# A change to a kernel

A Trainium2 kernel in raw Bass for eight cores. Each change is traced through the code before it is run; then its result is given, and at the end why.

## The inputs

From the reference program:

~~~python
D_MODEL = 1024
BATCH = 1
SEQ = 256
DEPTH = 1
DEC_BATCH = 1
DEC_SEQ = 1024
PAST_LEN = 256
GRID_W = 64
N_MOD = 6
RET_HEADS = 8
RET_DK = 64
RET_DV = 64
RET_WIDTH = RET_HEADS * RET_DV
RET_QK_WIDTH = RET_HEADS * RET_DK
RET_CHUNK = 128
RWKV_HEADS = 8
RWKV_HD = 64
RWKV_WIDTH = RWKV_HEADS * RWKV_HD
LORA_W = 64
LORA_A = 64
LORA_G = 128
CONV_W = 3
PEER_HEADS = 8
N_KEYS = 128
N_EXPERTS = N_KEYS * N_KEYS
PEER_DQ = 256
PEER_TOPK = 16
PEER_BLOCK = 128
ROPE_BASE = 10000.0
NORM_EPS = 1e-6
GN_EPS = 64e-5
IN_SIZES = (RET_QK_WIDTH, RET_QK_WIDTH, RET_WIDTH, RET_WIDTH,
            RWKV_WIDTH, RWKV_WIDTH, RWKV_WIDTH, LORA_W, LORA_A, LORA_G,
            D_MODEL, D_MODEL)
IN_COLS = sum(IN_SIZES)
IN_SPLITS = tuple(sum(IN_SIZES[:i + 1]) for i in range(len(IN_SIZES) - 1))
kernel_name = 'hybrid_retention_rwkv7_peer_diffusion_step'
~~~

The reference program's inputs, by name, type and shape, before any split over the cores:

~~~text
x_prompt: float32 [1, 256, 1024]
x_sample: float32 [1, 1024, 1024]
state_ret: float32 [1, 1, 2, 8, 64, 64]
state_rwkv: float32 [1, 1, 2, 8, 64, 64]
c: float32 [1, 1024]
c_ctx: float32 [1024]
ada_w: float32 [1, 1024, 6144]
ada_b: float32 [1, 6144]
norm1_g: float32 [1, 1024]
w_in: float32 [1, 1024, 5888]
ret_decay: float32 [1, 2, 8]
ret_gn_w: float32 [1, 512]
ret_gn_b: float32 [1, 512]
rwkv_conv: float32 [1, 3, 1536]
rwkv_w0: float32 [1, 2, 512]
rwkv_w2: float32 [1, 2, 64, 512]
rwkv_a0: float32 [1, 2, 512]
rwkv_a2: float32 [1, 2, 64, 512]
rwkv_g2: float32 [1, 128, 512]
rwkv_k_k: float32 [1, 512]
rwkv_k_a: float32 [1, 512]
rwkv_r_k: float32 [1, 8, 64]
rwkv_gn_w: float32 [1, 512]
rwkv_gn_b: float32 [1, 512]
w_br_a: float32 [1, 512, 1024]
w_br_b: float32 [1, 512, 1024]
w_out: float32 [1, 1024, 1024]
norm2_g: float32 [1, 1024]
peer_wq: float32 [1, 1024, 2048]
peer_keys: float32 [1, 8, 2, 128, 128]
peer_u: float32 [1, 16384, 1024]
peer_v: float32 [1, 16384, 1024]
final_norm_g: float32 [1024]
~~~

## The kernel

This version passes the check below. Parts that the changes do not touch are left out, as marked.

~~~python
import math
from contextlib import ExitStack
import numpy as np
import concourse.bass as bass
from concourse import mybir
from concourse.alu_op_type import AluOpType as ALU
ACT = mybir.ActivationFunctionType
AX = mybir.AxisListType
F32 = mybir.dt.float32
F32R = mybir.dt.float32r
U32 = mybir.dt.uint32
P = 128
# ... lines 13 to 16 left out
H, HD = 8, 64
PAIRS = H // 2
MODS = 6
CH = 64
OWN_CH = 3
OWN = OWN_CH * CH
SLOTS = T_LAT // CH - OWN_CH + 1
FOR = SLOTS * CH
OWN_W = OWN + 2
EDGES = OWN_W + FOR
TX = EDGES + 2 * SLOTS
# ... lines 28 to 30 left out
TM = OWN // 2
FT = (SLOTS + 1) // 2
LATENT_STARTS = [0, 171, 342, 512, 684, 832]
CTX_STARTS = [0, 64]
PT = 2 * math.ceil(T_LAT / len(LATENT_STARTS) / 2)
SHIFT = OWN - PT
TP = PT // 2
NORM_EPS, GN_EPS = 1e-6, 64e-5
DECAY = math.exp(-0.5)
BASE = 8
LEVELS = [8, 16, 32]
NL = len(LEVELS)
# ... lines 43 to 49 stand in the diff
BATCH = 32
QKV_N = 256
QKV = 6
N_KEYS = 128
TOPK = 16
LANES = [slice(0, HD), slice(HD, P)]
LANE = 2 * TOPK
TOK = P // LANE
GROUP = BATCH // TOK
def linker(eng, sem):
    count = [0]
    def link(ins, behind=0):
        count[0] += 1
        ins.then_inc(sem, 1)
        if count[0] > behind:
            eng.wait_ge(sem, count[0] - behind)
    return link
# ... lines 67 to 73 left out
    def sb(name, shape, dt=F32):
        return ctx.enter_context(nc.sbuf_tensor(name, shape, dt))
    def pb(name, shape, dt=F32):
        return ctx.enter_context(nc.psum_tensor(name, shape, dt))
    def sem(name):
        taken.append(nc.alloc_semaphore(name))
        return taken[-1]
# ... lines 81 to 100 left out
        mm = nc.tensor.matmul(out, a, b, start=start and n == 0, stop=stop and n == len(passes) - 1)
    return mm
def entry_and_wide(nc, d, g, hh, hl, h_own, w, out, raw, first, lent, rs, sq):
# ... lines 104 to 111 left out
    with ExitStack() as ctx:
        sb, pb, sem = opener(nc, ctx)
# ... lines 114 to 117 left out
        cT, sig = sb("en_cT", [P, KD]), sb("en_sig", [P, KD])
        mean, eps = sb("en_mean", [P, P]), sb("en_eps", [P, 1])
        inside = sb("wp_inside", [P, TX])
        wh, wl = ([sb(f"wp_w{q}{u}", [P, KD, P], F32R) for u in range(2)] for q in "hl")
        ps = [[pb(f"wp_ps{u}{n}", [P, 512]) for n in range(3)] for u in range(2)]
        cols, late = pb("en_cols", [P, 2 * KD]), pb("md_cols", [P, (MODS - 2) * KD])
        qkv = raw[:].rearrange("p (k n) -> p k n", k=KD)
        in_c, in_small, c_s, const_s, sq_s, sum_s, root_s, scaled_s, hi_s, full_s, low_s = (
            sem("en_" + n) for n in ("in_c", "in_small", "c", "const", "sq", "sum", "root", "scaled", "hi", "full", "low"))
        pe_sum_s, dve_sum_s, pool_sum_s, turned_s, mod_s, link_s, linkp_s = (
            sem("en_" + n) for n in ("pe_sum", "dve_sum", "pool_sum", "turned", "mod", "link", "linkp"))
        w_hi, w_lo, mm_done, copied, in_s, late_s, late_mod_s = (
            sem("wp_" + n) for n in ("whi", "wlo", "mm", "cp", "in", "late", "late_mod"))
# ... lines 131 to 152 left out
        with nc.Block() as block:
# ... lines 154 to 278 left out
            def _(dve):
# ... lines 280 to 329 left out
                V.tensor_tensor(first[1][:], qkv, first[0][:], ALU.subtract).then_inc(q_lo, 1)
                dve.wait_ge(late_s, PAIRS_OF)
                at = slice(2 * KD, MODS * KD)
                V.tensor_tensor(g["mod"][:, at], late[:], g["bias"][:, at], ALU.add).then_inc(late_mod_s, 1)
# ... lines 334 to 346 stand in the diff
        tiles = [(b, o, t) for b in range(QKV) for o, n in ((True, 2), (False, FT if b < 4 else 0)) for t in range(n)]
        last_of = {b: max(n for n, x in enumerate(tiles) if x[0] == b) for b in range(QKV)}
        def rows(o, t):
            return TM if o else (P if 2 * t + 2 <= SLOTS else CH)
# ... lines 351 to 356 stand in the diff
            @block.tensor
            def _(pe):
                for n, (b, o, t) in enumerate(tiles):
                    if b and tiles[n - 1][0] != b:
                        pe.wait_ge(w_lo, b)
                    if n >= NP:
                        pe.wait_ge(copied[n % 2], (n - NP) // 2 + 1)
# ... lines 364 to 368 left out
                    mm.then_inc(mm_done, 1)
# ... lines 370 to 374 left out
            def _(act):
                def split(b):
                    if b >= 2:
# ... lines 378 to 388 stand in the diff
            @block.vector
            def _(dve):
# ... lines 391 to 396 stand in the diff
                for n in range(1, len(tiles) + 1, 2):
                    if n < len(tiles):
# ... lines 399 to 443 stand in the diff
        ident = sb("r_ident", [P, P])
        pkv = [pb(f"r_pkv{r}", [P, PAIRS, P]) for r in range(2)]
        shared = [pb(f"r_shared{u}", [P, 512]) for u in range(2)]
# ... lines 447 to 486 stand in the diff
                sp.wait_ge(fin_s, 2)
                sp.dma_start(state_out, fin[:]).then_inc(states_stored, 16)
                sp.wait_ge(states_stored, 16)
            @block.scalar
            def _(act):
# ... lines 492 to 509 stand in the diff
                for r in range(2):
                    for j in range(PAIRS):
                        A(qd[:, r, j, :], pos[:, r, :], ACT.Exp, scale=lgp[:, r, j:j + 1]).then_inc(tab_s, 1)
                def decays(h):
                    act.wait_ge(in_l, 16 * len(late))
                    if h >= 2:
                        act.wait_ge(mask_u, h - 1)
                    for r in range(2):
                        A(mt[h % 2][:, r, :, :], diff[:, r, :, :], ACT.Exp, scale=lgr[0:TM, r, h:h + 1]).then_inc(mask_e, 1)
# ... lines 519 to 534 stand in the diff
                A(oT[:], po[:, :, 0:OWN], ACT.Copy).then_inc(tcp_s, 1)
            @block.tensor
            def _(pe):
                MM = nc.tensor.matmul
                for step, n in order:
                    if step == "narrow":
                        pe.wait_ge(in_w[n % NW], 16 * (n // NW + 1))
                        if n >= 2:
                            pe.wait_ge(copied, n - 1)
# ... lines 544 to 546 left out
                    if step == "turn":
                        if n == 0:
                            pe.wait_ge(in_c, 16 * len(consts))
                            pe.wait_ge(orot_s, 1)
                        t, a = divmod(n, 2)
                        if n >= 2:
                            pe.wait_ge(tcp_s, n - 1)
                        for j in range(PAIRS):
                            mm = nc.tensor.transpose(ptr[n % 2][:, j, :], rot[:, 2 * t + a, j * P:(j + 1) * P], ident[0:TM, 0:TM])
                        mm.then_inc(tr_s, 1)
                    if step == "foreign":
# ... lines 558 to 564 stand in the diff
                        e, j = n % 2, n // 2
                        pe.wait_ge(tcp_s, 4)
                        if n >= 2:
                            pe.wait_ge(pm_s, n - 1)
# ... lines 569 to 571 left out
                        mm.then_inc(sc_s, 1)
# ... lines 573 to 584 left out
                    if step == "last":
                        pe.wait_ge(ok_s, 1)
                        pe.wait_ge(edge_s, 1)
                        for r in range(2):
                            for j in range(PAIRS):
                                for t in range(2):
                                    mm = MM(pkv[r][:, j, :], ok[:, r, t, j * P:(j + 1) * P],
                                            own[:, t, 512 + j * P:512 + (j + 1) * P], start=(t == 0), stop=(t == 1))
                        mm.then_inc(kvo_s, 1)
            @block.vector
            def _(dve):
# ... lines 596 to 671 stand in the diff
                for r, part in ((0, FW), (1, BW)):
                    for e in range(2):
                        ins = TT(edge[LANES[e], part, :], edge[LANES[e], part, :], pkv[r][LANES[e], :, LANES[e]], ALU.add)
                ins.then_inc(edge_s, 1)
                for r in range(2):
                    ins = TT(ok[:, r].rearrange("p t (h c) -> p t h c", h=H),
# ... lines 678 to 690 stand in the diff
                           owd[:].unsqueeze(3).broadcast_to([P, 2, PAIRS, HD]), ALU.mult).then_inc(fin_s, 1)
                    if h + 4 < H:
                        dve.wait_ge(pm_s, h + 1)
                        mask_of(h + 4)
                dve.wait_ge(kvo_s, 1)
                dve.wait_ge(fin_s, 1)
# ... lines 697 to 699 left out
                ins.then_inc(fin_s, 1)
# ... lines 701 to 704 left out
NORM_CONSTANTS = {"c_blk": [P, P], "gn_wb": [P, 2, 2, PAIRS], "c_place": [P, 2]}
def foreign_operands(nc, d, shared, wide, fx, fv, fg, h_own, narrow, ahead):
    CUT = 8 * CH
    NW = 3
    blocks = iter(range(EARLY, NARROW))
    more = lambda n: [("narrow", next(blocks)) for _ in range(n)]
    order = [("gates", 0)] + more(2)
    for j in range(PAIRS):
        order += [("centre", j + 1)] * (j + 1 < PAIRS) + [("square", j)] + [("gates", j + 1)] * (j + 1 < PAIRS)
        order += more(1) + [("norm", j)] + more(3 if j < PAIRS - 1 else 2)
    with ExitStack() as ctx:
        sb, pb, sem = opener(nc, ctx)
        wa = sb("fo_wa", [P, SLOTS, P])
        lora, eps = sb("fo_lora", [P, FOR]), sb("fo_eps", [P, 1])
        blk, cols, tap, bias = (shared[n] for n in ("c_blk", "rw_cols", "rw_ftap", "rw_fbias"))
        reset, real = sb("fo_reset", [P, FOR]), sb("fo_real", [P, FOR])
# ... lines 721 to 728 left out
        ps = [pb(f"nf_ps{u}", [P, OWN_W]) for u in range(2)]
        (next_s, init_s, lora_s, zw_s, za_s, sw_s, a_s, sqr_s, n2_s, norm_s, u_s, e_s, done_s, link_s) = (
            sem("fo_" + x) for x in ("next", "init", "lora", "zw", "za", "sw", "a", "sqr", "n2", "norm", "u", "e", "done", "link"))
        kc_s, kept_s, kmid_s, vmid_s, reset_s, real_s, inw_s = (
            sem("fo_" + x) for x in ("kc", "kept", "kmid", "vmid", "reset", "real", "inw"))
        mm_done, copied = sem("nf_mm"), sem("nf_cp")
# ... lines 735 to 737 left out
        edge = lambda n, side: wide[:, n, EDGES + side * SLOTS:EDGES + (side + 1) * SLOTS].unsqueeze(2)
# ... lines 739 to 858 left out
                def values(j):
                    link(conv(fv[:, j, :], WV + j, j, 1, vmid_s))
                    dve.wait_ge(real_s, 16)
                    link(TT(fv[:, j, :], fv[:, j, :], real[:], ALU.mult))
                def decays(j):
                    u = j % 2
                    dve.wait_ge(sw_s, j + 1)
                    dve.wait_ge(reset_s, 16)
                    link(V.tensor_tensor_scan(cum[u][:], reset[:], sw[u][:], 0.0, ALU.mult, ALU.add))
                    c3 = slots(cum[u][:])
                    link(V.tensor_scalar(small[:], c3[:, :, CH - 1], -0.5, None, ALU.mult))
                    link(TT(c3, c3, over(small[:], [P, SLOTS, CH]), ALU.add))
                    TT(u2[u][:], cum[u][:], sw[u][:], ALU.subtract).then_inc(u_s, 1)
# ... lines 872 to 900 left out
        for at, src in side:
            ins = eng.tensor_tensor(tmp[:, :, at], src, tap[:, :, at], ALU.mult)
        link(ins)
        ins = eng.tensor_tensor(out, out, tmp, ALU.add)
# ... lines 905 to 907 left out
def own_operands(nc, shared, wide, narrow, ox, ov, og, bonus, ahead):
    with ExitStack() as ctx:
        sb, pb, sem = opener(nc, ctx)
        lora, eps, omka = sb("oo_lora", [P, OWN]), sb("oo_eps", [P, 1]), sb("oo_omka", [P, PAIRS])
        blk, cols, wa, reset = (shared[n] for n in ("c_blk", "rw_cols", "rw_wa", "c_oreset"))
        shape = [P, PAIRS, OWN]
# ... lines 914 to 926 stand in the diff
                              [(slice(0, OWN), x[:, :, 2:2 + OWN])], [col(3 * q + t) for t in range(3)])
        with nc.Block() as block:
            @block.sync
# ... lines 930 to 932 left out
            def _(pool):
                link = linker(pool, linkp_s)
                conv(nc.gpsimd, link, rc[:], tv[:], narrow[:, WR:WR + PAIRS, :], 0).then_inc(rc_s, 1)
# ... lines 936 to 938 left out
            def _(act):
# ... lines 940 to 943 left out
                def gates(r):
# ... lines 945 to 956 left out
                for r in range(2):
                    act.wait_ge(u_s, r + 1)
                    last = cum[:].rearrange("p j (c t) -> p j c t", t=CH)[:, :, :, CH - 1]
                    A(og[:, :, r, :], last, ACT.Exp, scale=-DECAY).then_inc(e_s, 1)
                    if r == 0:
                        act.wait_ge(bon_s, 1)
                    A(eR[:], (cum, u2)[r][:], ACT.Exp, scale=(-DECAY, DECAY)[r]).then_inc(e_s, 1)
                    act.wait_ge(e_s, 4 * r + 2)
                    A(u2[:], u2[:], ACT.Exp, scale=-DECAY).then_inc(e_s, 1)
                    A(cum[:], cum[:], ACT.Exp, scale=DECAY).then_inc(e_s, 1)
# ... lines 967 to 974 stand in the diff
                pe.wait_ge(lora_s, 2)
                def gates(r):
# ... lines 977 to 994 left out
            def _(dve):
# ... lines 996 to 1005 left out
                flat = lambda t: t[:].rearrange("p j t -> p (j t)")
                for r in range(2):
# ... lines 1008 to 1026 left out
                    TT(ox[:, :, r, QK, :], kd[:], eN[:], ALU.mult).then_inc(done_s, 1)
                    dve.wait_ge(done_s, r + 1)
                    if r == 0:
# ... lines 1030 to 1035 stand in the diff
        ("c_own_block", [P, CH // BASE]),
        ("c_blocks", [P, P]),
        ("c_mar", [P, 2, 2 * CH]),
# ... lines 1039 to 1045 left out
def rwkv(nc, constants, fx, fv, fg, ox, ov, og, yT, state_out, states_stored):
    U = 2 * PAIRS
    shape = [P, PAIRS, HD]
# ... lines 1049 to 1056 left out
    def prepare(g):
# ... lines 1058 to 1061 left out
        if groups[g][0] == "foreign":
            first = [[job("BA")], [("compact", g), job("KA")], [job("TV")]]
        else:
            first = [[job("BA0"), job("BA1")], [("compact", g), job("KA0")], [job("KA1"), job("TV")]]
        return first[0:2] + [first[2] + [job("low")], solve[0:2] + [job("TB")], solve[2:] + [job("TK")], []]
    carries = lambda i: [("carry", i, part) for part in ("X", "U", "S")] + ([("carry", i, "Y")] if i >= SLOTS else [])
    steps = sum(prepare(0), [])
    early = [("prepare", 1, name) for name in ("BA", "KA")]
    for step, row in zip(early, (4, BASE - 1)):
# ... lines 1071 to 1077 left out
        ahead = [[step for step in gap if step not in early] for gap in prepare(g + 1)]
# ... lines 1079 to 1087 left out
        sb, pb, sem = opener(nc, ctx)
        own_row, own_block, blocks, mar, lev, first, keep, cap, none, init, ident = constants.values()
# ... lines 1090 to 1101 left out
        edge, fin = sb("rw_edge", [P, U, HD]), sb("rw_fin", [P, U, HD])
        part, begin2 = fin[:].rearrange("p (r j) c -> p r j c", r=2), fin[:, 0:PAIRS, :]
# ... lines 1104 to 1107 left out
        pxu, ps = pb("rw_pxu", [P, U, CH]), pb("rw_ps", [P, U, CH])
# ... lines 1109 to 1486 left out
    shape = [P, PAIRS, OWN]
    with ExitStack() as ctx:
        sb, pb, sem = opener(nc, ctx)
# ... lines 1490 to 1493 left out
        ps = [pb(f"gn_ps{u}", [P, PAIRS, 256]) for u in range(2)]
        pg = pb("gn_pg", [P, PAIRS, 256])
        in_s, next_s, eps_s, sum_s, dev_s, sq_s, var_s, root_s, gate_s, out_s, link_s, linkp_s = (
            sem("gn_" + x) for x in ("in", "next", "eps", "sum", "dev", "sq", "var", "root", "gate", "out", "link", "linkp"))
# ... lines 1498 to 1559 left out
        sb, pb, sem = opener(nc, ctx)
        merged, t1 = sb("mg_m", [P, KD, PT]), [sb(f"mg_t{u}", [P, 2, OWN]) for u in range(2)]
        ps = [pb(f"mg_ps{u}", [P, 2, OWN]) for u in range(2)]
        po = [pb(f"mg_po{u}", [P, PT]) for u in range(2)]
# ... lines 1564 to 1567 left out
        in_x, mm_s, t_s, m_s, omm_s, out_s, next_s, link_s = (
            sem("mg_" + x) for x in ("in_x", "mm", "t", "m", "omm", "out", "next", "link"))
# ... lines 1570 to 1660 left out
def peer(nc, d, constants, w, g, h2, x1, store, stored):
# ... lines 1662 to 1665 left out
    CHUNKS = -(-TP // TOK)
    TPX = CHUNKS * TOK
# ... lines 1668 to 1673 left out
    rows = lambda n: LANE * min(TOK, TP - n % CHUNKS * TOK)
# ... lines 1675 to 1679 left out
        sb, pb, sem = opener(nc, ctx)
        keys, iota, ident, diag = constants.values()
        qT = [sb(f"ps_qT{u}", [P, PT]) for u in range(2)]
        sc = sb("ps_sc", [TP, H, 2, 2, N_KEYS])
# ... lines 1684 to 1687 left out
        top, pos = sb("ps_top", [TP, 2, TOPK]), sb("ps_pos", [TP, 2, TOPK], U32)
# ... lines 1689 to 1699 left out
        lane, mask = sb("pe_lane", [P, TOK]), sb("pe_mask", [P, GROUP, BATCH])
# ... lines 1701 to 1705 left out
        one = sb("pe_one", [TP, TPX, LANE], F32R)
# ... lines 1707 to 1721 left out
        flat = lambda x: x[:].rearrange("p h c a b -> p (h c a) b")
# ... lines 1723 to 2043 left out
def program(nc, d, out):
    blocks = lambda tensors, name: [(t[:], d[name][n]) for n, t in enumerate(tensors)]
    load = lambda tensors: [(t[:], d[name]) for name, t in tensors.items()]
    with ExitStack() as left:
        sb = lambda ctx, name, shape, dt=F32, side="left": ctx.enter_context(nc.sbuf_tensor(name, shape, dt, side=side))
        states_stored, y_stored = (nc.alloc_semaphore(n) for n in ("states_stored", "y_stored"))
# ... lines 2050 to 2053 left out
        g["one"] = sb(left, "one", [P, 1])
        h_own = sb(left, "h_own", [P, KD, OWN_W])
        x1 = h_own[:, :, 0:PT]
        with ExitStack() as mixers:
            pairs = lambda name: sb(mixers, name, [P, PAIRS, OWN])
            oT, bonus = pairs("oT"), pairs("bonus")
            fg, og = sb(mixers, "fg", [P, PAIRS, SLOTS]), sb(mixers, "og", [P, PAIRS, 2, OWN_CH])
            projected = ExitStack()
            with projected:
                normed, tokens = ExitStack(), ExitStack()
                side = lambda ctx, name, shape, dt=F32: sb(ctx, name, shape, dt, "right")
                hh = side(normed, "h_hi", [P, KD, TX], F32R)
                with ExitStack() as ctx:
                    lent = [side(ctx, f"md_lent{u}", [P, KD, ADA_N]) for u in range(4)]
                hl = side(normed, "h_lo", [P, KD, TX], F32R)
                raw = side(normed, "raw", [P, KD * QKV_N])
                with ExitStack() as ctx:
                    rs, sq = side(ctx, "en_rs", [P, TX]), [side(ctx, f"en_sq{u}", [P, TX]) for u in range(2)]
                pre = [side(normed, n, [P, KD, QKV_N], F32R) for n in ("qp_first_h", "qp_first_l")]
                first = ExitStack()
                ww = [side(first, f"wp_w{u}", [P, KD, P]) for u in range(2)]
# ... lines 2075 to 2089 stand in the diff
                foreign_operands(nc, d, {**shared, **foreign}, wide, fx, fv, fg, h_own, narrow, load(window))
                ox, ov = right(operands)("ox", [P, PAIRS, 2, 4, OWN]), right(operands)("ov", [P, PAIRS, OWN])
                constants = scan_constants(right(operands))
                own_operands(nc, {**shared, **foreign, **window}, wide, narrow, ox, ov, og, bonus, load(constants))
# ... lines 2094 to 2104 left out
def chunk_masks():
    s, t = np.arange(CH)[:, None], np.arange(CH)[None, :]
    before = [s < t, s > t]
# ... lines 2108 to 2110 left out
    both = lambda m: np.ascontiguousarray(np.tile(m, (2,) + (1,) * (m.ndim - 1)).astype(np.float32))
    return {"c_mar": both(mar), "c_lev": both(lev)}
def rope(tokens, latent):
# ... lines 2114 to 2117 left out
    cos = np.repeat(np.cos(ang)[:, :, None, :], 2, axis=2).reshape(-1, HD)
# ... lines 2119 to 2123 left out
    before, after = start, seq - start - OWN
# ... lines 2125 to 2135 left out
    rows = lambda w, n: np.ascontiguousarray(w.reshape(KD, P, n, -1).transpose(2, 1, 0, 3))
# ... lines 2137 to 2178 left out
    own = np.arange(start - 1, start + OWN + 1)
# ... lines 2180 to 2183 left out
    dist, here = np.zeros((2, FT * P), np.float32), np.zeros((2, FT * P), np.float32)
    tok = np.zeros(FT * P, np.int64)
    for s, (r, tokens, real) in enumerate(slots):
        at = slice(s * CH, (s + 1) * CH)
# ... lines 2188 to 2191 left out
    foreign = np.concatenate([inside(t) for _, t, _ in slots])
    sums_on = foreign * np.concatenate([[0], foreign[:-1]]) * (np.arange(FOR) % CH != 0)
    tiles = lambda v: np.ascontiguousarray(v.reshape(2, FT, P).transpose(2, 0, 1))
    scale = np.float32(HD ** -0.5)
    fcos, fsin = rope(tok, latent)
# ... lines 2197 to 2199 left out
    first, keep, cap, none = np.zeros((2, SLOTS)), np.ones(SLOTS), np.zeros((2, SLOTS)), np.ones(2)
# ... lines 2201 to 2217 left out
        "c_fdist": tiles(dist), "c_fhere": tiles(here), "c_steps": everywhere([start, seq - start - OWN]),
# ... lines 2219 to 2229 left out
    shared = shared_inputs(a)
# ... lines 2231 to 2240 left out
        latent, _, _, given, _ = plan(c)
        y[latent][given:given + PT] = r[c]["out_y"].reshape(PT, D)
    heads = lambda s: s.reshape(2, HD, 2, PAIRS, HD).transpose(2, 3, 0, 1, 4).reshape(2, H, HD, HD)
    ends = lambda n: np.stack([heads(r[CORES - 1][n])[0], heads(r[CORES - len(CTX_STARTS)][n])[1]])
    full = lambda s: np.ascontiguousarray(s)[None, None]
    return (y[False][None], y[True][None], full(ends("out_ret")), full(ends("out_rwkv").transpose(0, 1, 3, 2)))
~~~

## The check

Each version is built for the chip and then run in the instruction-level simulator with its race detector on. The run must end, and the outputs must be finite and agree with the reference within bounds. A version can fail by a data race, a semaphore race, a deadlock, NaN or inf, wrong values, a read of memory that it has not written, or a refusal by the build. The simulator fills memory that was never written with NaN and refuses most reads of bytes that still belong to an earlier tile.

## Change 1, to the kernel above

~~~diff
--- before.py
+++ after.py
@@ -43,7 +43,7 @@
 QA, QR, QB, QK = range(4)
 FA, FB, FK = range(3)
 WR, RG, DG, GA, GB, NARROW = 0, 4, 8, 9, 17, 25
-EARLY = RG + PAIRS
+EARLY = WR + PAIRS
 WK, WV, DWDA, WIDE = 0, 4, 8, 9
 ADA_N = 256
 MERGE_NW, PEER_NW = 3, 3
@@ -334,13 +334,22 @@
                 dve.wait_ge(late_mod_s, 1)
                 V.scalar_tensor_tensor(g["gain2"][:], g["mod"][:, 4 * KD:5 * KD], 1.0, g["n2g"][:], ALU.add, ALU.mult)\
                     .then_inc(late_mod_s, 1)
-def qkv_projection(nc, hh, hl, weights, raw, first, own, fkv):
+def decay_tables(sb):
+    return {name: sb("r_" + name, shape) for name, shape in (
+        ("lgp", [P, 2, PAIRS]), ("lgr", [P, 2, H]), ("dist", [P, 2, FT]), ("here", [P, 2, FT]), ("tmp", [P, 4, 16]),
+        ("fdec", [P, 2, FT, H]), ("tail", [TM, 2, 2]), ("odec", [TM, 2, 2, H]))}
+def qkv_projection(nc, d, decay, hh, hl, weights, raw, first, own, fkv):
     NP = 4
     with ExitStack() as ctx:
         sb, pb, sem = opener(nc, ctx)
         w = raw[:].rearrange("p (k n) -> p k n", k=KD)
         wh, wl = ([half, sb(f"qp_w{x}", [P, KD, QKV_N], F32R)] for x, half in zip("hl", first))
         ps = [pb(f"qp_ps{u}", [P, QKV_N]) for u in range(NP)]
+        lgp, lgr, dist, here, tmp, fdec, tail, odec = decay.values()
+        fcos, fsin = sb("qp_fcos", [P, FT, HD]), sb("qp_fsin", [P, FT, HD // 2])
+        turn1, turn2 = (sb(f"qp_turn{u}", [P, QKV_N]) for u in range(2))
+        in_d, in_f, abs_s, one_s, log_s, arg_s, exp_s, dec_s, link_s, linka_s, keys_s = (
+            sem("qp_" + x) for x in ("in_d", "in_f", "abs", "one", "log", "arg", "exp", "dec", "link", "linka", "keys"))
         w_hi, w_lo, mm_done, zeroed = (sem("qp_" + x) for x in ("whi", "wlo", "mm", "zeroed"))
         copied = [sem(f"qp_cp{u}") for u in range(2)]
         in_w = sem("qp_in_w")
@@ -351,6 +360,10 @@
         with nc.Block() as block:
             @block.sync
             def _(sp):
+                for t, name in ((lgp, "decay_part"), (lgr, "decay_row"), (dist, "c_fdist"), (here, "c_fhere"), (tail, "c_tail")):
+                    sp.dma_start(t[:], d[name]).then_inc(in_d, 16)
+                for t, name in ((fcos, "c_fcos"), (fsin, "c_fsin")):
+                    sp.dma_start(t[:], d[name]).then_inc(in_f, 16)
                 for b in range(2, QKV):
                     sp.wait_ge(w_lo, b - 1)
                     sp.dma_start(w, weights[b]).then_inc(in_w, 16)
@@ -378,11 +391,30 @@
                         act.wait_ge(in_w, 16 * (b - 1))
                         act.wait_ge(mm_done, last_of[b - 2] + 1)
                     nc.scalar.activation(wh[b % 2][:], w, ACT.Copy).then_inc(w_hi, 1)
+                A = nc.scalar.activation
+                link = linker(act, linka_s)
+                def logs(step):
+                    if step == 0:
+                        act.wait_ge(in_d, 80)
+                        A(tmp[:, 0, 0:8], lgp[:].rearrange("p a b -> p (a b)"), ACT.Abs)
+                        link(A(tmp[:, 1, :], lgr[:].rearrange("p a b -> p (a b)"), ACT.Abs))
+                        A(tmp[:, 2, 0:8], tmp[:, 0, 0:8], ACT.Exp, scale=-1.0)
+                        A(tmp[:, 3, :], tmp[:, 1, :], ACT.Exp, scale=-1.0).then_inc(abs_s, 1)
+                    if step == 1:
+                        act.wait_ge(one_s, 2)
+                        A(tmp[:, 2, 0:8], tmp[:, 2, 0:8], ACT.Ln)
+                        A(tmp[:, 3, :], tmp[:, 3, :], ACT.Ln).then_inc(log_s, 1)
+                    if step == 2:
+                        act.wait_ge(arg_s, 1)
+                        A(odec[:], odec[:], ACT.Exp)
+                        A(fdec[:], fdec[:], ACT.Exp).then_inc(exp_s, 1)
                 split(1)
                 for n in range(0, len(tiles), 2):
                     act.wait_ge(mm_done, n + 1)
                     out, x = copy_out(n)
                     nc.scalar.activation(out, x, ACT.Copy).then_inc(copied[0], 1)
+                    if n < 6:
+                        logs(n // 2)
                     for b in range(2, QKV):
                         if n <= last_of[b - 2] < n + 2:
                             split(b)
@@ -391,6 +423,44 @@
                 def split(b):
                     dve.wait_ge(w_hi, b)
                     nc.vector.tensor_tensor(wl[b % 2][:], w, wh[b % 2][:], ALU.subtract).then_inc(w_lo, 1)
+                V = nc.vector
+                TT = V.tensor_tensor
+                link = linker(dve, link_s)
+                def logs(step):
+                    if step == 0:
+                        dve.wait_ge(abs_s, 1)
+                        V.tensor_scalar(tmp[:, 2, 0:8], tmp[:, 2, 0:8], 1.0, None, ALU.add).then_inc(one_s, 1)
+                        V.tensor_scalar(tmp[:, 3, :], tmp[:, 3, :], 1.0, None, ALU.add).then_inc(one_s, 1)
+                    if step == 1:
+                        dve.wait_ge(log_s, 1)
+                        for lg, q, n in ((lgp, 2, 8), (lgr, 3, 16)):
+                            v = lg[:].rearrange("p a b -> p (a b)")
+                            link(V.scalar_tensor_tensor(v, v, 0.0, tmp[:, q, 0:n], ALU.min, ALU.subtract))
+                        for r in range(2):
+                            ins = TT(fdec[:, r], dist[:, r, :].unsqueeze(2).broadcast_to([P, FT, H]),
+                                     lgr[:, r, :].unsqueeze(1).broadcast_to([P, FT, H]), ALU.mult)
+                            ins = TT(odec[:, r], tail[:, r, :].unsqueeze(2).broadcast_to([TM, 2, H]),
+                                     lgr[0:TM, r, :].unsqueeze(1).broadcast_to([TM, 2, H]), ALU.mult)
+                        ins.then_inc(arg_s, 1)
+                    if step == 2:
+                        dve.wait_ge(exp_s, 1)
+                        TT(fdec[:], fdec[:], here[:].unsqueeze(3).broadcast_to([P, 2, FT, H]), ALU.mult).then_inc(dec_s, 1)
+                def turn_keys(t):
+                    if t == 0:
+                        dve.wait_ge(in_f, 32)
+                        dve.wait_ge(copied[0], last_of[1] // 2 + 1)
+                        dve.wait_ge(copied[1], (last_of[1] + 1) // 2)
+                    x = fkv[:, t, 0:2 * QKV_N]
+                    v = x.rearrange("p (h s j f) -> p h s j f", h=H, s=2, j=2)
+                    heads = x.rearrange("p (h c) -> p h c", h=H)
+                    sine = fsin[:, t, :].rearrange("p (s f) -> p s f", s=2).unsqueeze(1).broadcast_to([P, H, 2, 16])
+                    each = lambda t: t[:].rearrange("p (h s f) -> p h s f", h=H, s=2)
+                    TT(each(turn1), v[:, :, :, 0, :], sine, ALU.mult)
+                    link(TT(each(turn2), v[:, :, :, 1, :], sine, ALU.mult))
+                    link(TT(heads, heads, fcos[:, t, :].unsqueeze(1).broadcast_to([P, H, HD]), ALU.mult))
+                    TT(v[:, :, :, 0, :], v[:, :, :, 0, :], each(turn2), ALU.subtract).then_inc(keys_s, 1)
+                    TT(v[:, :, :, 1, :], v[:, :, :, 1, :], each(turn1), ALU.add).then_inc(keys_s, 1)
+                    dve.wait_ge(keys_s, 2 * t + 2)
                 if SLOTS % 2:
                     nc.vector.memset(fkv[CH:P, FT - 1, :], 0.0).then_inc(zeroed, 1)
                 split(1)
@@ -399,45 +469,41 @@
                         dve.wait_ge(mm_done, n + 1)
                         out, x = copy_out(n)
                         nc.vector.tensor_copy(out, x).then_inc(copied[1], 1)
+                    if n < 6:
+                        logs(n // 2)
+                    t = (n - last_of[1]) // 2 - 1
+                    if 0 <= t < FT:
+                        turn_keys(t)
                     for b in range(2, QKV):
                         if n - 1 <= last_of[b - 2] < n + 1:
                             split(b)
-def retention(nc, d, own, fkv, oT, h_own, narrow, state_out, states_stored, ahead):
+def retention(nc, d, decay, own, fkv, oT, h_own, narrow, state_out, states_stored, ahead):
     NW = 3
     LAST_AT = 4
-    order, blocks = [], iter([("narrow", n) for n in range(EARLY)])
-    for n, before in enumerate((4, 1, 1, 1)):
-        order += [next(blocks) for _ in range(before)] + [("turn", n)]
-    order += list(blocks) + [("foreign", 0), ("foreign", 1), ("score", 0)]
+    order = [("foreign", 0), ("foreign", 1), ("narrow", 0), ("turn", 0), ("narrow", 1), ("turn", 1), ("narrow", 2), ("turn", 2),
+             ("turn", 3), ("narrow", 3), ("score", 0)]
     for h in range(H):
         order += [("score", h + 1)] * (h + 1 < H) + [("sum", h)] + [("last", 0)] * (h == LAST_AT)
     QS, KS = slice(1024, 1536), slice(0, 512)
     with ExitStack() as ctx:
         sb, pb, sem = opener(nc, ctx)
-        lgp, lgr = sb("r_lgp", [P, 2, PAIRS]), sb("r_lgr", [P, 2, H])
-        tmp = sb("r_tmp", [P, 4, 16])
-        dist = sb("r_dist", [P, 2, FT])
-        here = sb("r_here", [P, 2, FT])
+        lgp, lgr, fdec, odec = (decay[n] for n in ("lgp", "lgr", "fdec", "odec"))
         steps = sb("r_steps", [P, 2])
         pos = sb("r_pos", [P, 2, OWN])
         diff = sb("r_diff", [TM, 4, 2, OWN])
-        tail = sb("r_tail", [TM, 2, 2])
         cos, sin = sb("r_cos", [TM, 2, 2, HD]), sb("r_sin", [TM, 2, 2, HD // 2])
-        fcos, fsin = sb("r_fcos", [P, FT, HD]), sb("r_fsin", [P, FT, HD // 2])
-        fdec = sb("r_fdec", [P, 2, FT, H])
-        odec = sb("r_odec", [TM, 2, 2, H])
         r0 = sb("r_r0", [P, 2 * PAIRS, HD])
         r0d, owd = sb("r_r0d", [P, 2, PAIRS]), sb("r_owd", [P, 2, PAIRS])
         qd = sb("r_qd", [P, 2, PAIRS, OWN])
         mt = [sb(f"r_mt{u}", [TM, 2, 2, OWN]) for u in range(2)]
-        fx, fk = sb("r_fx", [P, FT, 512]), sb("r_fk", [P, FT, 512])
+        mask = [sb(f"r_mask{u}", [TM, 2, OWN]) for u in range(4)]
+        fk = [sb(f"r_fk{u}", [P, FT, 512]) for u in range(2)]
         rot = sb("r_rot", [TM, 4, 512])
         flat = lambda t: t[:].rearrange("p t c -> p (t c)")
-        ft1, ft2 = (flat(fk)[:, q * FT * 256:(q + 1) * FT * 256].rearrange("p (t c) -> p t c", t=FT) for q in range(2))
-        t1, t2 = (flat(fk)[0:TM, q * 1024:(q + 1) * 1024].rearrange("p (t c) -> p t c", t=4) for q in range(2))
-        xc = fx[0:TM, 0:4, :]
-        ok = flat(fk)[0:TM, 0:2048].rearrange("p (r t c) -> p r t c", r=2, t=2)
+        ok = flat(fk[0])[0:TM, 0:2048].rearrange("p (r t c) -> p r t c", r=2, t=2)
         qkT = sb("r_qkT", [P, 2, PAIRS, OWN])
+        spare = qkT[0:TM].rearrange("p a j t -> p (a j t)")
+        t1, t2 = ([spare[:, (2 * u + q) * 256:(2 * u + q + 1) * 256].unsqueeze(1) for u in range(2)] for q in range(2))
         qs = qd
         edge, fin = sb("r_edge", [P, 2 * PAIRS, HD]), sb("r_fin", [P, 2 * PAIRS, HD])
         pm = [sb(f"r_pm{u}", [TM, 2, OWN]) for u in range(2)]
@@ -447,40 +513,30 @@
         ptr = [b[:, 0:PAIRS * TM].rearrange("p (j t) -> p j t", j=PAIRS) for b in shared]
         psc = [b[0:TM, 0:2 * OWN].rearrange("p (t i) -> p t i", t=2) for b in shared]
         w = [sb(f"np_w{u}", [P, KD, P]) for u in range(NW)]
-        sig = sb("np_sig", [P, PAIRS, OWN_W])
-        spare = sig[0:TM].rearrange("p j t -> p (j t)")
-        both = lambda t: t.rearrange("p (t i) -> p t i", t=2)
-        mask = [sb(f"r_mask{u}", [TM, 2, OWN])[:] for u in range(2)] + [both(spare[:, u * 2 * OWN:(u + 1) * 2 * OWN]) for u in range(2)]
         ps = [pb(f"np_ps{u}", [P, OWN_W]) for u in range(2)]
-        mm_done, copied, sig_done, silu_s, masked_s = (sem("np_" + x) for x in ("mm", "cp", "sig", "silu", "masked"))
+        mm_done, copied, masked_s = (sem("np_" + x) for x in ("mm", "cp", "masked"))
         in_w = [sem(f"np_in_w{u}") for u in range(NW)]
         next_s = sem("r_next")
         om = sb("h_om", [P, 2])
         po = pb("r_po", [P, PAIRS, 256])
-        (in_c, in_e, in_f, in_l, abs_s, dec_s, lg_s, tab_s, mask_e, mask_u, link_s, fk_s, kvf_s, orot_s, tr_s, tcp_s, ok_s,
-         kvo_s, edge_s, qs_s, sc_s, pm_s, po_s, fin_s, arg_s) = (sem("r_" + n) for n in (
-             "in_c", "in_e", "in_f", "in_l", "abs", "dec", "lg", "tab", "mask_e", "mask_u", "link", "fk", "kvf", "orot", "tr", "tcp",
-             "ok", "kvo", "edge", "qs", "sc", "pm", "po", "fin", "arg"))
+        (in_c, in_e, in_l, tab_s, mask_e, mask_u, link_s, fk_s, kvf_s, orot_s, tr_s, tcp_s, ok_s,
+         kvo_s, edge_s, qs_s, sc_s, pm_s, po_s, fin_s) = (sem("r_" + n) for n in (
+             "in_c", "in_e", "in_l", "tab", "mask_e", "mask_u", "link", "fk", "kvf", "orot", "tr", "tcp",
+             "ok", "kvo", "edge", "qs", "sc", "pm", "po", "fin"))
         FW, BW = slice(0, PAIRS), slice(PAIRS, 2 * PAIRS)
         early = ((cos, "c_cos"), (sin, "c_sin"))
-        turns = ((fcos, "c_fcos"), (fsin, "c_fsin"))
-        consts = ((lgp, "decay_part"), (lgr, "decay_row"), (dist, "c_fdist"), (here, "c_fhere"), (steps, "c_steps"),
-                  (pos, "c_pos"), (tail, "c_tail"), (ident, "c_ident"))
+        consts = ((steps, "c_steps"), (pos, "c_pos"), (ident, "c_ident"))
         late = ((diff, "c_diff"), (r0, "ret_state"), (om, "c_ohalo"))
-        LATE_AT = 4
         with nc.Block() as block:
             @block.sync
             def _(sp):
                 for t, name in early:
                     sp.dma_start(t[:], d[name]).then_inc(in_e, 16)
-                for t, name in turns:
-                    sp.dma_start(t[:], d[name]).then_inc(in_f, 16)
+                for t, name in late:
+                    sp.dma_start(t[:], d[name]).then_inc(in_l, 16)
                 for n in range(NW):
                     sp.dma_start(w[n][:], d["w_narrow"][n]).then_inc(in_w[n], 16)
                 for n in range(NW, EARLY):
-                    if n == LATE_AT:
-                        for t, name in late:
-                            sp.dma_start(t[:], d[name]).then_inc(in_l, 16)
                     sp.wait_ge(mm_done, n - NW + 1)
                     sp.dma_start(w[n % NW][:], d["w_narrow"][n]).then_inc(in_w[n % NW], 16)
                 load_ahead(sp, next_s, ahead)
@@ -492,18 +548,7 @@
                 A = nc.scalar.activation
                 for t, name in consts:
                     act.dma_start(t[:], d[name]).then_inc(in_c, 16)
-                link = linker(act, abs_s)
                 act.wait_ge(in_c, 16 * len(consts))
-                A(tmp[:, 0, 0:8], lgp[:].rearrange("p a b -> p (a b)"), ACT.Abs)
-                link(A(tmp[:, 1, :], lgr[:].rearrange("p a b -> p (a b)"), ACT.Abs))
-                A(tmp[:, 2, 0:8], tmp[:, 0, 0:8], ACT.Exp, scale=-1.0)
-                link(A(tmp[:, 3, :], tmp[:, 1, :], ACT.Exp, scale=-1.0))
-                act.wait_ge(dec_s, 2)
-                A(tmp[:, 2, 0:8], tmp[:, 2, 0:8], ACT.Ln)
-                A(tmp[:, 3, :], tmp[:, 3, :], ACT.Ln).then_inc(lg_s, 1)
-                act.wait_ge(arg_s, 2)
-                A(fdec[:], fdec[:], ACT.Exp).then_inc(tab_s, 1)
-                A(odec[:], odec[:], ACT.Exp).then_inc(tab_s, 1)
                 for r in range(2):
                     A(r0d[:, r, :], lgp[:, r, :], ACT.Exp, scale=steps[:, r:r + 1]).then_inc(tab_s, 1)
                 A(owd[:], lgp[:], ACT.Exp, scale=float(OWN)).then_inc(tab_s, 1)
@@ -519,16 +564,16 @@
                 for step, n in order:
                     if step == "narrow":
                         act.wait_ge(mm_done, n + 1)
-                        if RG <= n < RG + PAIRS:
-                            A(sig[:, n - RG, :], ps[n % 2][:], ACT.Sigmoid).then_inc(sig_done, 1)
                         A(narrow[:, n, :], ps[n % 2][:], ACT.Copy).then_inc(copied, 1)
                     if step == "turn":
                         act.wait_ge(tr_s, n + 1)
                         t, a = divmod(n, 2)
                         A(qkT[:, a, :, t * TM:(t + 1) * TM], ptr[n % 2], ACT.Copy).then_inc(tcp_s, 1)
                     if step == "foreign":
-                        decays(2 * n)
-                        decays(2 * n + 1)
+                        decays(n)
+                    if step == "score" and n == 0:
+                        decays(2)
+                        decays(3)
                     if step == "score" and n >= 4:
                         decays(n)
                 act.wait_ge(po_s, H)
@@ -558,7 +603,7 @@
                         for j in range(PAIRS):
                             pe.wait_ge(fk_s, n * PAIRS + j + 1)
                             for t in range(FT):
-                                mm = MM(pkv[n][:, j, :], fk[:, t, j * P:(j + 1) * P], fkv[:, t, 512 + j * P:512 + (j + 1) * P],
+                                mm = MM(pkv[n][:, j, :], fk[n][:, t, j * P:(j + 1) * P], fkv[:, t, 512 + j * P:512 + (j + 1) * P],
                                         start=(t == 0), stop=(t == FT - 1))
                             mm.then_inc(kvf_s, 1)
                     if step == "score":
@@ -596,76 +641,40 @@
                 V = nc.vector
                 TT = V.tensor_tensor
                 link = linker(dve, link_s)
+                def decayed_keys(r, j):
+                    at, heads = slice(j * P, (j + 1) * P), slice(2 * j, 2 * j + 2)
+                    pair = lambda t: t[:, :, at].rearrange("p t (h c) -> p t h c", h=2)
+                    TT(pair(fk[r]), pair(fkv), fdec[:, r, :, heads].unsqueeze(3).broadcast_to([P, FT, 2, HD]), ALU.mult)\
+                        .then_inc(fk_s, 1)
                 half = lambda w, j: w.rearrange("p a (b j f) -> p (a b) j f", j=2, f=16)[:, :, j, :]
                 full = lambda w: w.rearrange("p a (b f) -> p (a b) f", f=16)
-                def rotate(x, out, xc, t1, t2, cs, sn, rows, n):
+                def rotate(x, out, t1, t2, cs, sn):
                     heads = lambda a: a.rearrange("p a (h c) -> p a h c", h=H)
-                    ins = TT(heads(xc), heads(x), cs.unsqueeze(2).broadcast_to([rows, n, H, HD]), ALU.mult)
-                    for q in range(n):
-                        v = x[:, q, :].rearrange("p (h s j f) -> p h s j f", h=H, s=2, j=2)
-                        s_ = sn[:, q, :].rearrange("p (s f) -> p s f", s=2).unsqueeze(1).broadcast_to([rows, H, 2, 16])
-                        for j, t in ((0, t1), (1, t2)):
-                            ins = TT(t[:, q, :].rearrange("p (h s f) -> p h s f", h=H, s=2), v[:, :, :, j, :], s_, ALU.mult)
+                    v = x[:, 0, :].rearrange("p (h s j f) -> p h s j f", h=H, s=2, j=2)
+                    s_ = sn[:, 0, :].rearrange("p (s f) -> p s f", s=2).unsqueeze(1).broadcast_to([TM, H, 2, 16])
+                    TT(heads(out), heads(x), cs.unsqueeze(2).broadcast_to([TM, 1, H, HD]), ALU.mult)
+                    for j, t in ((0, t1), (1, t2)):
+                        ins = TT(t[:, 0, :].rearrange("p (h s f) -> p h s f", h=H, s=2), v[:, :, :, j, :], s_, ALU.mult)
                     link(ins)
-                    TT(half(out, 0), half(xc, 0), full(t2), ALU.subtract)
-                    return TT(half(out, 1), half(xc, 1), full(t1), ALU.add)
+                    TT(half(out, 0), half(out, 0), full(t2), ALU.subtract)
+                    return TT(half(out, 1), half(out, 1), full(t1), ALU.add)
+                for r in range(2):
+                    for j in range(PAIRS):
+                        decayed_keys(r, j)
                 dve.wait_ge(in_e, 16 * len(early))
                 for t in range(2):
                     for a, part in ((0, QS), (1, KS)):
                         n = slice(2 * t + a, 2 * t + a + 1)
-                        ins = rotate(own[:, t:t + 1, part], rot[:, n], xc[:, n], t1[:, n], t2[:, n], cos[:, t, a:a + 1, :],
-                                     sin[:, t, a:a + 1, :], TM, 1)
-                ins.then_inc(orot_s, 1)
-                dve.wait_ge(orot_s, 1)
-                dve.wait_ge(in_c, 16 * len(consts))
-                dve.wait_ge(abs_s, 2)
-                V.tensor_scalar(tmp[:, 2, 0:8], tmp[:, 2, 0:8], 1.0, None, ALU.add).then_inc(dec_s, 1)
-                V.tensor_scalar(tmp[:, 3, :], tmp[:, 3, :], 1.0, None, ALU.add).then_inc(dec_s, 1)
-                dve.wait_ge(lg_s, 1)
-                for lg, q, w in ((lgp, 2, 8), (lgr, 3, 16)):
-                    v = lg[:].rearrange("p a b -> p (a b)")
-                    link(V.scalar_tensor_tensor(v, v, 0.0, tmp[:, q, 0:w], ALU.min, ALU.subtract))
-                for r in range(2):
-                    TT(fdec[:, r], dist[:, r, :].unsqueeze(2).broadcast_to([P, FT, H]),
-                       lgr[:, r, :].unsqueeze(1).broadcast_to([P, FT, H]), ALU.mult)
-                    ins = TT(odec[:, r], tail[:, r, :].unsqueeze(2).broadcast_to([TM, 2, H]),
-                             lgr[0:TM, r, :].unsqueeze(1).broadcast_to([TM, 2, H]), ALU.mult)
-                    ins.then_inc(arg_s, 1)
-                dve.wait_ge(in_f, 16 * len(turns))
-                link(rotate(fkv[:, :, KS], fx[:], fx[:], ft1, ft2, fcos[:], fsin[:], P, FT))
-                dve.wait_ge(tab_s, 1)
-                link(TT(fdec[:], fdec[:], here[:].unsqueeze(3).broadcast_to([P, 2, FT, H]), ALU.mult))
-                def decayed_keys(r, j):
-                    if r:
-                        dve.wait_ge(kvf_s, j + 1)
-                    at, heads = slice(j * P, (j + 1) * P), slice(2 * j, 2 * j + 2)
-                    pair = lambda t: t[:, :, at].rearrange("p t (h c) -> p t h c", h=2)
-                    TT(pair(fk), pair(fx), fdec[:, r, :, heads].unsqueeze(3).broadcast_to([P, FT, 2, HD]), ALU.mult).then_inc(fk_s, 1)
+                        link(rotate(own[:, t:t + 1, part], rot[:, n], t1[a], t2[a], cos[:, t, a:a + 1, :], sin[:, t, a:a + 1, :]))
+                dve.sem_inc(orot_s, 1)
                 def mask_of(h):
                     dve.wait_ge(mask_e, 2 * h + 2)
                     link(TT(mt[h % 2][:], mt[h % 2][:], diff[:, 2:4], ALU.mult))
-                    TT(mask[h % 4], mt[h % 2][:, 0], mt[h % 2][:, 1], ALU.add).then_inc(mask_u, 1)
-                for j in range(PAIRS):
-                    decayed_keys(0, j)
+                    TT(mask[h % 4][:], mt[h % 2][:, 0], mt[h % 2][:, 1], ALU.add).then_inc(mask_u, 1)
                 dve.wait_ge(in_l, 16 * len(late))
-                for j in range(PAIRS):
-                    decayed_keys(1, j)
-                    if j < 2:
-                        mask_of(j)
-                    if j == 2:
-                        dve.wait_ge(copied, EARLY)
-                        dve.wait_ge(sig_done, PAIRS)
-                        TT(narrow[:, RG:RG + PAIRS, :], narrow[:, RG:RG + PAIRS, :], sig[:], ALU.mult).then_inc(silu_s, 1)
-                        dve.wait_ge(silu_s, 1)
-                v = narrow[:, 0:PAIRS, 0:OWN_W:OWN_W - 1]
-                TT(v, v, om[:].unsqueeze(1).broadcast_to([P, PAIRS, 2]), ALU.mult).then_inc(masked_s, 1)
-                for h in range(2, 4):
+                for h in range(2):
                     mask_of(h)
-                dve.wait_ge(tab_s, 13)
-                dve.wait_ge(tcp_s, 4)
-                for r in range(2):
-                    ins = TT(qs[:, r], qkT[:, 0], qd[:, r], ALU.mult)
-                ins.then_inc(qs_s, 1)
+                dve.wait_ge(tab_s, 11)
                 link(TT(edge[:].rearrange("p (r j) c -> p r j c", r=2), r0[:].rearrange("p (r j) c -> p r j c", r=2),
                         r0d[:].unsqueeze(3).broadcast_to([P, 2, PAIRS, HD]), ALU.mult))
                 dve.wait_ge(kvf_s, 2 * PAIRS)
@@ -678,13 +687,22 @@
                              rot[:, 1:4:2, :].rearrange("p t (h c) -> p t h c", h=H),
                              odec[:, r].unsqueeze(3).broadcast_to([TM, 2, H, HD]), ALU.mult)
                 ins.then_inc(ok_s, 1)
+                dve.wait_ge(tcp_s, 4)
+                for r in range(2):
+                    ins = TT(qs[:, r], qkT[:, 0], qd[:, r], ALU.mult)
+                ins.then_inc(qs_s, 1)
+                for h in range(2, 4):
+                    mask_of(h)
+                dve.wait_ge(copied, EARLY)
+                v = narrow[:, 0:PAIRS, 0:OWN_W:OWN_W - 1]
+                TT(v, v, om[:].unsqueeze(1).broadcast_to([P, PAIRS, 2]), ALU.mult).then_inc(masked_s, 1)
                 for h in range(H):
                     u = h % 2
                     dve.wait_ge(mask_u, h + 1)
                     dve.wait_ge(sc_s, h + 1)
                     if h >= 2:
                         dve.wait_ge(po_s, h - 1)
-                    TT(pm[u][:], psc[u], mask[h % 4], ALU.mult).then_inc(pm_s, 1)
+                    TT(pm[u][:], psc[u], mask[h % 4][:], ALU.mult).then_inc(pm_s, 1)
                     if h == 1:
                         dve.wait_ge(edge_s, 1)
                         TT(fin[:].rearrange("p (r j) c -> p r j c", r=2), edge[:].rearrange("p (r j) c -> p r j c", r=2),
@@ -914,13 +932,14 @@
         rc, kc, kk, sq, rkk, sw, a, cum, u2, kd, tv = (
             sb("oo_" + x, shape) for x in ("rc", "kc", "kk", "sq", "rkk", "sw", "a", "cum", "u2", "kd", "tv"))
         eR = rkk
+        silu = sb("oo_silu", [P, PAIRS, OWN_W])
         small = sb("oo_small", [P, PAIRS * OWN_CH])
         zw, za, n2 = (pb("oo_" + x, [P, PAIRS, 256]) for x in ("zw", "za", "n2"))
         bn = n2
         (init_s, lora_s, zw_s, za_s, sw_s, a_s, kkr_s, sqr_s, n2_s, norm_s, rkk_s, bon_s, u_s, e_s, done_s, v_s,
-         link_s, linkp_s, rc_s, next_s, open_s) = (sem("oo_" + x) for x in (
+         link_s, linkp_s, rc_s, next_s, open_s, silu_s) = (sem("oo_" + x) for x in (
              "init", "lora", "zw", "za", "sw", "a", "kkr", "sqr", "n2", "norm", "rkk", "bon", "u", "e", "done", "v",
-             "link", "linkp", "rc", "next", "open"))
+             "link", "linkp", "rc", "next", "open", "silu"))
         col = lambda n: over(cols[:, :, n], shape)
         def conv(eng, link, out, tmp, x, q):
             return short_conv(eng, link, out, tmp, x[:, :, 1:1 + OWN], [(slice(0, OWN), x[:, :, 0:OWN])],
@@ -967,8 +986,9 @@
                     if r == 0:
                         act.wait_ge(done_s, 1)
                         gates(1)
+                        A(silu[:], narrow[:, RG:RG + PAIRS, :], ACT.Sigmoid).then_inc(open_s, 1)
                         A(narrow[:, DG:NARROW, :], narrow[:, DG:NARROW, :], ACT.Sigmoid).then_inc(open_s, 1)
-                act.wait_ge(open_s, 1)
+                act.wait_ge(open_s, 2)
             @block.tensor
             def _(pe):
                 MM = nc.tensor.matmul
@@ -1030,6 +1050,9 @@
                         dve.wait_ge(v_s, 1)
                         dve.wait_ge(bon_s, 1)
                         TT(bonus[:], bn[:, :, 0:OWN], ov[:], ALU.mult)
+                dve.wait_ge(open_s, 1)
+                TT(narrow[:, RG:RG + PAIRS, :], narrow[:, RG:RG + PAIRS, :], silu[:], ALU.mult).then_inc(silu_s, 1)
+                dve.wait_ge(silu_s, 1)
 def scan_constants(sb):
     return {name: sb("rw_" + name, shape) for name, shape in (
         ("c_own_row", [P, BASE]),
@@ -2075,15 +2098,16 @@
                 wide = sb(projected, "wide", [P, WIDE, TX])
                 entry_and_wide(nc, d, g, hh, hl, h_own, ww, wide, raw, pre, lent, rs, sq)
                 first.close()
+                decay = decay_tables(lambda name, shape: sb(tokens, name, shape))
                 own, fkv = sb(tokens, "ret_own", [TM, 2, 1536]), sb(tokens, "ret_fkv", [P, FT, 1024])
-                qkv_projection(nc, hh, hl, d["w_qkv"], raw, pre, own, fkv)
+                qkv_projection(nc, d, decay, hh, hl, d["w_qkv"], raw, pre, own, fkv)
                 normed.close()
                 right = lambda stack: lambda name, shape: sb(stack, name, shape, side="right")
                 narrow = right(left)("narrow", [P, NARROW, OWN_W])
                 shared = operand_constants(right(left), NORM_CONSTANTS)
                 operands = ExitStack()
                 foreign = operand_constants(right(operands), FOREIGN_CONSTANTS)
-                retention(nc, d, own, fkv, oT, h_own, narrow, out["ret"], states_stored, load(foreign) + load(shared))
+                retention(nc, d, decay, own, fkv, oT, h_own, narrow, out["ret"], states_stored, load(foreign) + load(shared))
                 tokens.close()
                 fx, fv = right(operands)("fx", [P, PAIRS, 3, FOR]), right(operands)("fv", [P, PAIRS, FOR])
                 window = operand_constants(lambda name, shape: sb(projected, name, shape), OWN_CONSTANTS)
~~~

### Trace

1. Hunks in order.
- `EARLY` goes from `RG + PAIRS` = 8 to `WR + PAIRS` = 4.
- `decay_tables` is new, on the `tokens` stack. `qkv_projection` gains `qp_fcos`, `qp_fsin`, two `qp_turn` tiles and 11 semaphores.
- Its sync queue gains five loads on `in_d` and two on `in_f`. ACT gains `logs(0..2)`; DVE gains `logs` and `turn_keys`, in place on `fkv`.
- `retention`: new `order`; the tables, `fx` and `sig` go; two `fk` tiles and four whole masks come; `t1`, `t2` lie in `qkT`; `late` is loaded early; `tab_s` drops from 13 to 11; the silu product goes.
- `own_operands`: `oo_silu`, `silu_s`, a second `open_s` increment, and the silu product on DVE.
- `program`: passes `decay`.

2. Sizes: `SLOTS` = 1024/64 - 3 + 1 = 14 (the last start is 832, plus 192 = 1024), `FOR` = 896, `FT` = 7, `TX` = 194 + 896 + 28 = 1118, KD = 8. Does the projection still fit? Bytes per partition:
- `hh`, `hl` 71552; `raw` 8192; four half-weight tiles 32768; `wide` 40248;
- `own` 12288; `fkv` 28672; `h_own` 6208; `oT`, `bonus` 6144; `fg`, `og` 320;
- decay tables 32+64+56+56+256+448+16+128 = 1056;
- the new `qp` tiles 1792+896+2048 = 4736.

The sum is 212184. The Trainium skill's SBUF page gives about 208 KiB usable, about 212800 bytes, so about 600 remain for `one` and the `g` tensors. Visible ones (`mod` 192, `bias` 192, `n2g`, `gain2`) fit; lines 2050-2053 are left out. No overflow is shown, but the margin is thin.

3. `logs`: can the handshake stall or miss? The five `in_d` loads give 80, which ACT awaits. ACT at n=0 ends with `abs_s` 1; DVE at n=1 adds 1.0 twice, `one_s` 2; ACT at n=2 takes Ln, `log_s` 1; DVE at n=3 forms `lgp`, `lgr` with a `link` wait after each, then `fdec`, `odec`, `arg_s` 1; ACT at n=4 exponentiates, `exp_s` 1; DVE at n=5 multiplies by `here`. Each wait is met by the other queue's earlier trip. DVE's reads of `dist`, `tail`, `here` are ordered through ACT's `in_d` wait and `abs_s`. The first weight `split` in these loops falls at n=8 and n=9, after all of it.

4. `turn_keys`: does it touch keys not yet copied? Blocks 0 to 3 have 9 tiles each, so `last_of` is 8, 17, 26, 35, 37, 39. At n=19, t = (19-17)//2 - 1 = 0; at n=25, t=3; at n=31, t=6. Waits: `copied[0]` >= 17//2+1 = 9 (even tiles 0 to 16) and `copied[1]` >= 18//2 = 9 (odd tiles 1 to 17). Both counts cover blocks 0 and 1 exactly. Later copies write value columns 512 and up. Both sine products complete at the `link` before the in-place cosine product, which is itself linked before the halves; `dve.wait_ge(keys_s, 2 * t + 2)` frees the turn tiles. The signs match `rotate`. Closed.

5. `retention`, DVE start: `decayed_keys` reads turned `fkv` and `fdec`, both from the previous block, and raises `fk_s` to 8. PE `foreign` 0 waits 1 to 4, `foreign` 1 waits 5 to 8, each with its own `fk[n]`. Then `rotate` puts temporaries in `qkT[0:TM]`: columns up to 1024 of 1536. ACT overwrites `qkT` only after `tr_s`, which follows PE's `orot_s` wait, and `dve.sem_inc(orot_s, 1)` stands behind the last `link` wait, so those reads have completed. `ok` aliases `fk[0]`, and the DVE has passed `kvf_s` 8 before writing it. Closed.

6. Masks: `decays(0)` and `decays(1)` run at the foreign steps. DVE makes masks 0 and 1, so `mask_u` is 2; ACT at `("score", 0)` needs `mask_u` 1 and 2 for `decays(2)` and `decays(3)`. DVE's `mask_of(2)` comes after `tcp_s` 4, which ACT gives before that step. `decays(4)` waits `mask_u` 3, and `mask_of(4)` waits `pm_s` 1. No cycle. `tab_s`: 2 + 1 + 8 = 11, as awaited.

7. Narrow blocks in `retention`: the order holds blocks 0, 1, 2, 3, and the sync loop `range(NW, EARLY)` runs n=3 only, waiting `mm_done` 1. `dve.wait_ge(copied, EARLY)` asks 4 and ACT makes 4. The constant and the list agree here.

8. `EARLY` is also read in `foreign_operands`: `blocks = iter(range(EARLY, NARROW))`, whose consumers the diff does not alter. Does the list still draw every block? The start draws `more(2)`, 2. For j=0, 1, 2 it draws `more(1)` + `more(3)`, 4 each, 12. For j=3 it draws `more(1)` + `more(2)`, 3. The total is 17. Before the change the range was 8 to 24, 17 blocks, an exact match. Now it is 4 to 24, 21 blocks. The draws give 4, 5 (start), 6 to 9 (j=0), 10 to 13, 14 to 17, then 18, 19, 20. Blocks 21, 22, 23, 24 are never drawn; `next` does not raise because the iterator ends with values left. The printed order has no `list(blocks)` for the remainder, which the old `retention` order did have.

9. What follows from four undrawn blocks? They are the last four of `GB` = 17 to 24. `own_operands` reads `narrow[:, DG:NARROW, :]` for the sigmoid, so with no matmul for them that read meets bytes nothing wrote under `narrow`. That is certain if the kernel gets there.

10. Does it get there? `foreign_operands` has `NW = 3` weight slots, so a load numbered i >= 3 must wait for matmul i - 3, count i - 2, as `retention` does with `sp.wait_ge(mm_done, n - NW + 1)`. The sync queue's lines are left out. If they run to `NARROW` by the constant, as `retention`'s run to `EARLY`, loads number 0 to 20. Load 19 waits 17, which is reached; load 20 waits 18, while PE makes only 17. That wait is never met. Any wait for `NARROW - EARLY` copies fails likewise, 21 against 17. If instead the loads follow `order`, no hang occurs and the read of step 9 is the fault.

11. Silu in `own_operands`: `RG` blocks 4 to 7 are drawn in `foreign_operands`. ACT's first `open_s` increment follows the sigmoid into `silu`, DVE waits 1, and ACT ends on 2. `oo_silu` adds 3104 bytes; the total there depends on left-out constant shapes. No ordering fault is found.

12. Weighing: the projection and `retention` close, with a thin SBUF margin as a lesser risk. The certain fault is 17 draws against 21 blocks. It is met in `foreign_operands`, where a constant-bounded load loop waits for an eighteenth matmul that is never issued; failing that, it is met as a read of unwritten `narrow` blocks 21 to 24. The forecast is a hang, with the unwritten read as the alternative.

Verdict before the run: it deadlocks (chance of passing: 5 in 100).

### Result

The version deadlocked.

~~~text
DeadlockException: Deadlock detected!
simulate(): machine quiescent with 5 timeline(s) still parked — deadlock:
  Core 0: ACT is stuck at I-4137 (UnconditionalBranch, just after kernel.py:822): nf_cp (Sem124) is 17 and must be >= 21. Everything found on this core that adds to it has run; ACT I-3505 (Activation, kernel.py:822) is the last in program order.
  Core 0: DVE is stuck at I-4145 (EventSemaphore, just after kernel.py:906): barrier_Pool_Activation_PE_DVE_SP_release (Sem97) is 0 and must be >= 1. PL I-4150 (EventSemaphore, just before kernel.py:71) would add 4, but comes 1 instruction after I-4149, where PL is stuck; 11 more instructions would add to it.
  Core 0: SP is stuck at I-4147 (EventSemaphore, just after kernel.py:84): barrier_Pool_Activation_PE_DVE_SP_release (Sem97) is 0 and must be >= 1. PL I-4150 (EventSemaphore, just before kernel.py:71) would add 4, but comes 1 instruction after I-4149, where PL is stuck; 11 more instructions would add to it.
  Core 0: PE is stuck at I-4143 (EventSemaphore, just after kernel.py:854): barrier_Pool_Activation_PE_DVE_SP_release (Sem97) is 0 and must be >= 1. PL I-4150 (EventSemaphore, just before kernel.py:71) would add 4, but comes 1 instruction after I-4149, where PL is stuck; 11 more instructions would add to it.
  Core 0: PL is stuck at I-4149 (EventSemaphore, just before kernel.py:71): barrier_Pool_Activation_PE_DVE_SP_gather (Sem96) is 3 and must be >= 4. ACT I-4140 (Drain, just after kernel.py:822) would add 1, but comes 1 instruction after I-4137, where ACT is stuck; 44 more instructions would add to it.
~~~

## Trying a fix

Step 8 of the trace found this: 17 draws against 21 blocks. Core 0's ACT line confirms it, `nf_cp` 17 where 21 is required, the copy wait named in step 10. The remaining four lines are engines parked at the closing barrier behind ACT.

~~~diff
--- before.py
+++ after.py
@@ -730,5 +730,5 @@
     for j in range(PAIRS):
         order += [("centre", j + 1)] * (j + 1 < PAIRS) + [("square", j)] + [("gates", j + 1)] * (j + 1 < PAIRS)
-        order += more(1) + [("norm", j)] + more(3 if j < PAIRS - 1 else 2)
+        order += more(1) + [("norm", j)] + more(4 if j < PAIRS - 1 else 3)
     with ExitStack() as ctx:
         sb, pb, sem = opener(nc, ctx)
~~~

The draws become 2 + 3 * 5 + 4 = 21, exactly blocks 4 to 24, so `nf_cp` can reach 21 and `GB` is complete. `EARLY` stays 4. PE and ACT likely walk the same list, so a longer run of narrow steps should add no cycle. No tile grows. The risk is a left-out load count, or a value or ordering fault in `own_operands` or later, which the first run never completed. Chance of passing: 87 in 100.

The patched version passed the check.

The run confirms that drawing all 21 blocks ends the hang and that the outputs agree; the patched version was not run on a chip. The patch cures the fault by issuing the missing work, and gives up no part of the change. The forecast guessed at left-out lines where it has PE and ACT walk the same list. The pass shows no fault from the longer runs of narrow steps, but no hunk was tested alone.

## Why change 1 failed

The rule, from code and message: a wait must not ask for more increments than the program issues. Before the change these lines were protected only by a match of numbers: with `EARLY` at 8 the range held exactly the 17 blocks that the hand-written draws took. A chip would hang too: the Trainium skill's page on debugging hangs names unsatisfiable semaphore waits as a cause.

The trace in hindsight. Step 8 decided it: its recount of draws and blocks is correct.

Step 12 is false in "a constant-bounded load loop waits for an eighteenth matmul that is never issued": the parked wait is ACT's, for copies, and SP had finished and stood at the end barrier. Step 10 rested on left-out lines for its load-loop branch; its aside "21 against 17" for copies is the true mechanism. Its last sentence, that "no hang occurs" if the loads follow `order`, is false, and so is step 12's "failing that", which repeats it: SP got through its loads, and the block hung all the same, before the read of step 9.

The unwritten read of step 9 was not reached; it comes from the same missing blocks, and the patched version, drawing all of them, does not have it. The build accepted the program, and core 0 ran past the projection and `retention`, so the SBUF margin of step 2 and the handshakes of steps 3 to 7 caused no stop there. The patched version's pass bears out that they hold in the check.

To carry over. When a change moves a shared constant that divides work between two stages, recount every hand-written draw from that range in the unedited stage, since a Python iterator with values left over raises no error while a wait for the full count then never ends.
